# A change to a kernel

A Trainium2 kernel in Tile. Each change is traced through the code before it is run; then its result is given, and at the end why.

## The inputs

From the reference program:

~~~python
D_MODEL = 1024
BATCH = 1
SEQ = 1024
DEPTH = 1
GRID_W = 64
CTX_LEN = 256
LRU_WIDTH = 1024
LRU_HEADS = 8
LRU_HEAD_DIM = LRU_WIDTH // LRU_HEADS
LRU_C = 8.0
CONV_WIDTH = 4
CONV_PAD_LEFT = 2
CONV_PAD_RIGHT = CONV_WIDTH - 1 - CONV_PAD_LEFT
FOURIER_WIDTH = 512
FOURIER_GROUPS = 4
FOURIER_GROUP_DIM = FOURIER_WIDTH // FOURIER_GROUPS
N_BRANCHES = 2
IN_COLS = 2 * LRU_WIDTH + FOURIER_WIDTH + N_BRANCHES * D_MODEL
D_FF = 4 * D_MODEL
N_MOD = 6
EPS = 1e-6
POS_MAX_PERIOD = 10000.0
kernel_name = "hybrid_rglru_fnet_dit_block"
_drawn_inputs = setup_inputs
def setup_inputs(seed: int = 0) -> dict:
    key = jax.random.key(seed)
    ks = jax.random.split(key, 24)
    f32 = jnp.float32
    nrm = lambda k, shape, fan_in: jax.random.normal(k, shape, f32) * (fan_in ** -0.5)
    u = jax.random.uniform(ks[12], (DEPTH, 2, LRU_WIDTH), f32, minval=0.9, maxval=0.999)
    s = u ** (1.0 / LRU_C)
    lam = jnp.log(s) - jnp.log1p(-s)
    return {
        "x": jax.random.normal(ks[0], (BATCH, SEQ, D_MODEL), f32),
        "c": jax.random.normal(ks[1], (BATCH, D_MODEL), f32),
        "ctx": jax.random.normal(ks[2], (BATCH, CTX_LEN, D_MODEL), f32),
        "c_ctx": jax.random.normal(ks[3], (D_MODEL,), f32),
        "w_mod": nrm(ks[4], (DEPTH, D_MODEL, N_MOD * D_MODEL), D_MODEL),
        "b_mod": 0.01 * jax.random.normal(ks[5], (DEPTH, N_MOD * D_MODEL), f32),
        "g_mix": 1.0 + 0.05 * jax.random.normal(ks[6], (DEPTH, D_MODEL), f32),
        "w_in": nrm(ks[7], (DEPTH, D_MODEL, IN_COLS), D_MODEL),
        "conv_w": nrm(ks[8], (DEPTH, CONV_WIDTH, LRU_WIDTH), CONV_WIDTH),
        "conv_b": 0.01 * jax.random.normal(ks[9], (DEPTH, LRU_WIDTH), f32),
        "w_a": nrm(ks[10], (DEPTH, 2, LRU_HEADS, LRU_HEAD_DIM, LRU_HEAD_DIM), LRU_HEAD_DIM),
        "b_a": 0.01 * jax.random.normal(ks[11], (DEPTH, 2, LRU_WIDTH), f32),
        "w_x": nrm(ks[13], (DEPTH, 2, LRU_HEADS, LRU_HEAD_DIM, LRU_HEAD_DIM), LRU_HEAD_DIM),
        "b_x": 0.01 * jax.random.normal(ks[14], (DEPTH, 2, LRU_WIDTH), f32),
        "lam": lam,
        "w_lru_out": nrm(ks[15], (DEPTH, LRU_WIDTH, D_MODEL), LRU_WIDTH),
        "w_f_out": nrm(ks[16], (DEPTH, FOURIER_WIDTH, D_MODEL), FOURIER_WIDTH),
        "w_out": nrm(ks[17], (DEPTH, D_MODEL, D_MODEL), D_MODEL),
        "g_mlp": 1.0 + 0.05 * jax.random.normal(ks[18], (DEPTH, D_MODEL), f32),
        "w1": nrm(ks[19], (DEPTH, D_MODEL, D_FF), D_MODEL),
        "w2": nrm(ks[20], (DEPTH, D_FF, D_MODEL), D_FF),
        "g_final": 1.0 + 0.05 * jax.random.normal(ks[21], (D_MODEL,), f32),
    }
def setup_inputs(seed=0):
    import zlib
    import numpy as np
    out = dict(_drawn_inputs(seed))
    spreads = {}
    factors = {'conv_b': 4.135, 'b_a': 55.934, 'b_x': 22.208}
    for name, (base, spread) in spreads.items():
        noise = np.random.default_rng([zlib.crc32(name.encode()), seed]).standard_normal(out[name].shape)
        drawn = base * np.exp(spread * noise) if base else spread * noise
        out[name] = __import__('jax').numpy.asarray(drawn.astype(out[name].dtype))
    for name, factor in factors.items():
        out[name] = (out[name] * factor).astype(out[name].dtype)
    return out
~~~

## The kernel

This version passes the check below. Parts that the changes do not touch are left out, as marked.

~~~python
import math
from contextlib import ExitStack, contextmanager
import numpy as np
import concourse.bass as bass
import concourse.tile as tile
from concourse import mybir
from concourse._compat import with_exitstack
from concourse.masks import make_identity
F32 = mybir.dt.float32
F32R = mybir.dt.float32r
BF16 = mybir.dt.bfloat16
I32 = mybir.dt.int32
AF = mybir.ActivationFunctionType
ALU = mybir.AluOpType
P = 128
D = 1024
T = 1024
TC = 256
TL = T + TC
KT = 8
FF = 4096
HB = 512
NK = 258
PAGE = 1032
EPS = 1e-6
PRIO = 600
GC0 = math.sqrt(2.0 / math.pi)
GC1 = GC0 * 0.044715
V_C, V_CC, V_GMIX, V_GMLP, V_CW, V_CB, V_BA, V_BX, V_LAM = 0, 8, 16, 24, 32, 64, 72, 88, 104
V_SH1, V_SC1, V_SH2, V_SC2 = 120, 128, 136, 144
NV = 152
WIN_UY, WIN_UF, WIN_GA, WIN_GB = 8, 16, 20, 28
def f32(ap):
    return ap.bitcast(F32)
@with_exitstack
def block_kernel(es: ExitStack, tc: tile.TileContext, a, out):
    nc = tc.nc
    V, S, PE, G = nc.vector, nc.scalar, nc.tensor, nc.gpsimd
    dma = nc.sync.dma_start
    const = es.enter_context(tc.tile_pool(name="const", bufs=1))
    wp = es.enter_context(tc.tile_pool(name="wp", bufs=4))
    sm = es.enter_context(tc.tile_pool(name="sm", bufs=4))
    pg = es.enter_context(tc.tile_pool(name="pg", bufs=24))
    pools = {}
    def psum_pool(name, bufs):
        if "open" in pools:
            pools["open"].__exit__(None, None, None)
        pools["open"] = tc.tile_pool(name=name, bufs=bufs, space=bass.MemoryType.PSUM, reuse_waits="tile")
        pools["psum"] = pools["open"].__enter__()
    psum_pool("psum", 3)
    es.callback(lambda: pools["open"].__exit__(None, None, None))
    dram = es.enter_context(tc.tile_pool(name="dram", bufs=1, space=bass.MemoryType.DRAM))
    uid = [0]
    def nm(s):
        uid[0] += 1
        return f"{s}_{uid[0]}"
    def page(shape, dt=F32, pool=None, tag="s"):
        return (pool or pg).tile(shape, dt, tag=tag, name=nm("pg"))
    def mm_ps():
        return pools["psum"].tile([P, 1024], F32, tag="mm", name=nm("mm"))
    def sm_ps():
        return pools["psum"].tile([P, HB], F32, tag="sm", name=nm("smp"), bufs=2)
    def bank():
        return pools["psum"].tile([P, HB], F32, tag="bk", name=nm("bk"))
    def wr_tile():
        return wp.tile([P, 1024], F32, tag="wr", name=nm("wr"))
    def tiny(w, dt=F32):
        return sm.tile([P, 32], dt, tag="tiny", name=nm("tiny"), bufs=12)[:, 0:w]
    def split(src, hi, lo):
        return S.activation(hi, src, AF.Copy), V.tensor_tensor(lo, src, f32(hi), ALU.subtract)
    @contextmanager
    def after(*ops):
        with ExitStack() as st:
            for o in ops:
                st.enter_context(tc.issue_after(o.ins))
            yield
    class Stream:
        def __init__(self, items):
            self.items, self.raw, self.done, self.i = items, [], [], 0
        def take(self, prio=PRIO):
            if prio is not None:
                with tc.high_priority(offset=prio):
                    self.ahead()
            w = self.done[self.i]
            self.done[self.i] = None
            self.i += 1
            return w
        def ahead(self, split_to=None, load_to=None):
# ... lines 89 to 93 left out
            while len(self.done) < min(self.i + 3 if split_to is None else split_to, len(self.items)):
                j = len(self.done)
                r, shape = self.raw[j], self.items[j][1]
                h, l = (wp.tile([P, 1024], F32R, tag=t, name=nm(t), bufs=n)[:, 0:shape[1] * shape[2]]
# ... lines 98 to 114 left out
    def passes(w, x):
        return ((w[0], x[0]), (w[0], x[1]), (w[1], x[0]))
    ident = const.tile([P, P], F32, name="ident")
    make_identity(nc, ident)
    ones = const.tile([P, 1], F32, name="ones")
    V.memset(ones, 1.0)
    eps = const.tile([P, 1], F32, name="eps")
    V.memset(eps, EPS)
    pv = const.tile([P, NV], F32, name="pv")
    half = const.tile([P, 48], F32, name="half")
    def col(i, t=pv):
        return t[:, i:i + 1]
# ... lines 127 to 138 left out
        t2 = tiny(16)
# ... lines 140 to 143 left out
    silu = const.tile([P, 16], F32, name="silu")
    gb = const.tile([P, 16], F32, name="gb")
    lneg = const.tile([P, 16], F32, name="lneg")
    lhalf = const.tile([P, 16], F32, name="lhalf")
    def prep_lam():
        lam = pv[:, V_LAM:V_LAM + 16]
        ab, z, d, s2, acc = tiny(16), tiny(16), tiny(16), tiny(16), tiny(16)
        V.scalar_tensor_tensor(ab, lam, -1.0, lam, ALU.mult, ALU.max)
        S.activation(z, ab, AF.Exp, scale=-1.0)
# ... lines 153 to 164 left out
        V.tensor_scalar(lhalf, acc, -2.0, None, ALU.mult)
    def rstd(ss):
        r = tiny(ss.shape[1])
        S.activation(r, ss, AF.Sqrt, scale=1.0 / D, bias=eps)
        V.reciprocal(r, r)
        return r
    def square_sum(src, dst):
        j = sm.tile([P, 1024], BF16, tag="jk", name=nm("jk"), bufs=2)
        S.activation(j[:, 0:src.shape[1]], src, AF.Square, accum_out=dst)
    ga_d = dram.tile([KT, P, T], F32, name="ga_d")
    z_d = dram.tile([KT, P, T], F32, name="z_d")
    gt_d = dram.tile([2, D], F32, name="gt_d")
    gyb_d = dram.tile([KT, P, T], F32, name="gyb_d")
    x2_d = dram.tile([KT, P, D], F32, name="x2_d")
    act_d = dram.tile([FF // P, P, T], F32, name="act_d")
    mod = const.tile([P, 64], F32, name="mod")
    M_SH1, M_GS1, M_SHC, M_GSC, M_SH2, M_GS2 = 0, 8, 16, 24, 32, 40
    gacc, nacc = const.tile([P, D], F32, name="gacc"), [0]
    def gemv_load(kp, new):
        wm = [new([P, 2, 4 * P]) for _ in range(4)]
        for i in range(4):
            dma(wm[i], a["wm0"][kp, :, 2 * i:2 * i + 2, :])
        return wm
    def gemv_acc(wm, which, acc=None, ks=range(KT)):
        if acc is None:
            acc = gacc[:, 4 * P * (nacc[0] % 2):4 * P * (nacc[0] % 2 + 1)]
            nacc[0] += 1
        for k in ks:
            sc = col(8 * which + k, silu)
            w = wm[k // 2][:, k % 2, :]
            if k == 0:
                V.tensor_scalar(acc, w, sc, None, ALU.mult)
            else:
                V.scalar_tensor_tensor(acc, w, sc, acc, ALU.mult, ALU.add)
        return acc
    def gemv_cols(kp, which, acc, ps=None):
        ps = sm_ps() if ps is None else ps
        for j in range(4):
            PE.matmul(ps[:, j:j + 1], acc[:, P * j:P * (j + 1)], ones, start=True, stop=True)
        b, kt = (M_SH1, M_SHC)[which] + 2 * kp, 2 * kp
        d = mod[:, b + 8:b + 10]
        V.tensor_tensor(mod[:, b:b + 2], ps[:, 0:4:2], pv[:, V_SH1 + kt:V_SH1 + kt + 2], ALU.add)
        V.tensor_tensor(d, ps[:, 1:4:2], pv[:, V_GMIX + kt:V_GMIX + kt + 2], ALU.mult)
        V.tensor_tensor(d, d, gb[:, kt:kt + 2], ALU.add)
    class Gemvs:
        def __init__(self):
            self.order, self.k, self.acc = [1, 2, 0, 3], 0, gacc
        def steps(self, n, last=None):
            if self.k == KT:
                self.reduce()
            with after(*([last] if last else [])):
                for k in range(self.k, self.k + n):
                    w = wr_tile()
                    dma(w, a["wm1"][k, :, self.order[0] * D:(self.order[0] + 1) * D])
                    if k == 0:
                        V.tensor_scalar(self.acc, w, col(k, silu), None, ALU.mult)
                    else:
                        V.scalar_tensor_tensor(self.acc, w, col(k, silu), self.acc, ALU.mult, ALU.add)
                    self.k = k + 1
        def reduce(self):
            c0 = self.order.pop(0)
            self.k = 0
            if c0 in (0, 3):
                self.rows(c0 // 3)
            else:
                self.cols(c0)
        def rows(self, i):
            br = wr_tile()
            dma(br[0:1], a["brow"][i:i + 1])
            for h in range(2):
                s = slice(h * HB, (h + 1) * HB)
                ps = sm_ps()
                PE.matmul(ps[0:1], ones, self.acc[:, s], start=True, stop=True)
                V.tensor_tensor(br[0:1, s], br[0:1, s], ps[0:1], ALU.add)
            dma(gt_d[i:i + 1], br[0:1])
        def cols(self, c0):
            ps = sm_ps()
            for k in range(KT):
                PE.matmul(ps[:, k:k + 1], self.acc[:, k * P:(k + 1) * P], ones, start=True, stop=True)
            if c0 == 1:
                V.tensor_tensor(mod[:, M_SH2:M_SH2 + 8], ps[:, 0:8], pv[:, V_SH2:V_SH2 + 8], ALU.add)
            else:
                d = mod[:, M_GS2:M_GS2 + 8]
                V.tensor_tensor(d, ps[:, 0:8], pv[:, V_GMLP:V_GMLP + 8], ALU.mult)
                V.tensor_tensor(d, d, gb[:, 8:16], ALU.add)
# ... lines 250 to 252 left out
    a64 = const.tile([P, 2, 2, NK], F32R, tag="gt", name="a64")
    def lat_mm(ps, w, k):
        for i, (l, r) in enumerate(passes(w, hT[k])):
            for h in range(2):
                PE.matmul(ps[:, h * HB:(h + 1) * HB], l[:, k, :], r[:, h * HB:(h + 1) * HB],
                          start=k == 0 and i == 0, stop=k == KT - 1 and i == 2)
    def mm_lat(prio=PRIO):
        w = weights.take(prio)
        ps = mm_ps()
        for k in range(KT):
            lat_mm(ps, w, k)
        return ps
    with tc.tile_pool(name="xp", bufs=16, reuse_waits="tile") as xp:
        def xpage(shape, dt=F32):
            return page(shape, dt, xp, "x")
# ... lines 268 to 291 left out
        def add_pos(i):
            V.tensor_tensor(xs[i][:, 0:HB], xs[i][:, 0:HB], pos[i], ALU.add)
            V.tensor_tensor(xs[i][:, HB:D], xs[i][:, HB:D], ec2, ALU.add)
            square_sum(xs[i], ss[:, i:i + 1])
            rs.append(tiny(1))
            S.activation(rs[i], ss[:, i:i + 1], AF.Sqrt, scale=1.0 / D, bias=eps)
        def normalise(i):
            V.reciprocal(rs[i], rs[i])
            if i % 2 == 0 or i == KT - 1:
                S.activation(xs[i], xs[i], AF.Copy, scale=rs[i])
            else:
                V.tensor_scalar(xs[i], xs[i], rs[i], None, ALU.mult)
        def transposed(kt):
            pss = [sm_ps() for _ in range(2)]
            for h in range(2):
                for i in range(4):
                    PE.transpose(pss[h][:, i * P:(i + 1) * P], xs[4 * h + i][:, kt * P:(kt + 1) * P], ident)
            return pss
        def modulate(kt, pss, between=None):
            hf = xpage([P, T])
            for h in range(2):
                s = slice(h * HB, (h + 1) * HB)
                S.activation(hf[:, s], pss[h], AF.Identity, scale=col(M_GS1 + kt, mod), bias=col(M_SH1 + kt, mod))
                if between:
                    split(hf[:, s], *(t[:, s] for t in hT[kt]))
                    between(h)
            if not between:
                split(hf, *hT[kt])
# ... lines 320 to 343 left out
            def uf_mm(kt, gs=range(3)):
                for g in gs:
                    lat_mm(psf[g], wuf[g], kt)
# ... lines 347 to 366 left out
        def merge_gate(m, new=xpage):
            ps = mm_lat()
            g = new([P, T])
            S.activation(g, ps, AF.Tanh, scale=0.5)
            dma(ga_d[m], g)
        dcs = sm.tile([P, 130], F32, tag="dcs", name="dcs", bufs=1)
        dma(dcs, a["dcs"])
        dch = sm.tile([P, 130], F32R, tag="dch", name="dch", bufs=1)
        dcl = sm.tile([P, 130], F32R, tag="dcl", name="dcl", bufs=1)
        split(dcs, dch, dcl)
        tab = []
        def load_tab(i):
            r = page([P, 2, 2, NK], F32, xp, "x")
            dma(r, a["tab"][i])
            h, l = page([P, 2, 2, NK], F32R, xp, "x"), page([P, 2, 2, NK], F32R, xp, "x")
            split(r, h, l)
            tab.append((h, l, r))
        e256 = sm.tile([P, 2, 2], F32, tag="e256", name="e256", bufs=1)
        pq = [[page([P, 4, 256], F32R, xp, "x") for _ in range(2)] for _ in range(2)]
        p64 = sm.tile([P, 4, 4], F32, tag="p64", name="p64", bufs=1)
        def fourier_in(psu):
            u = xpage([P, T])
            S.activation(u, psu, AF.Copy)
            return u
# ... lines 391 to 421 left out
        def load_ctx():
            sc_ = tiny(2)
            for i in range(2):
                xt = xpage([P, D])
                dma(xt, a["ctx"][i * P:(i + 1) * P])
                square_sum(xt, sc_[:, i:i + 1])
                xcn.append(xt)
            r = rstd(sc_)
            for i in range(2):
                S.activation(xcn[i], xcn[i], AF.Copy, scale=r[:, i:i + 1])
        def ctx_in(kt):
            ps = sm_ps()
            for i in range(2):
                PE.transpose(ps[:, i * P:(i + 1) * P], xcn[i][:, kt * P:(kt + 1) * P], ident)
            hf = sm.tile([P, TC], F32, tag="jk", name=nm("hfc"), bufs=2)
            S.activation(hf, ps[:, 0:TC], AF.Identity, scale=col(M_GSC + kt, mod), bias=col(M_SHC + kt, mod))
            split(hf, hC[kt // 4][0][:, kt % 4, :], hC[kt // 4][1][:, kt % 4, :])
# ... lines 439 to 462 left out
        es256 = sm.tile([P, 3], F32, tag="es256", name="es256", bufs=1)
        V.tensor_copy(es256[:, 0:2], pse[:, 0:2])
        V.tensor_copy(es256[0:4, 2:3], pse[0:4, 2:3])
        ps = mm_ps()
# ... lines 467 to 495 left out
    with tc.tile_pool(name="lp", bufs=14, reuse_waits="tile") as lp:
        def lt(dt=F32, n=TL):
            return lp.tile([P, n], dt, tag="l" if n == TL else "t", name=nm("l"), bufs=12 if n == TL else 2)
        def conv(hd):
            w = weights.take()
            ps, pc = mm_ps(), sm_ps()
            for k in range(KT):
                lat_mm(ps, w, k)
                for i, (l, r) in enumerate(passes(w, hC[k // 4])):
                    PE.matmul(pc[:, 0:TC], l[:, k, :], r[:, k % 4, :],
                              start=k == 0 and i == 0, stop=k == KT - 1 and i == 2)
            with tc.high_priority(offset=150):
                return conv_out(hd, ps, pc)
        def conv_out(hd, ps, pc):
            xc = lt()
            for src, o0, n in ((ps, 0, T), (pc, T, TC)):
                dst = xc[:, o0:o0 + n]
                S.activation(dst, src[:, 0:n], AF.Identity, scale=col(V_CW + 16 + hd), bias=col(V_CB + hd))
                for k, d0, d1, s0 in ((0, 2, n, 0), (1, 1, n, 0), (3, 0, n - 1, 1)):
                    V.scalar_tensor_tensor(dst[:, d0:d1], src[:, s0:s0 + d1 - d0], col(V_CW + 8 * k + hd),
                                           dst[:, d0:d1], ALU.mult, ALU.add)
            xh, xl = lt(F32R), lt(F32R)
            split(xc, xh, xl)
            return xc, xh, xl
# ... lines 520 to 563 left out
        def gelu_out(hd, y):
            ps = mm_lat(PRIO if hd + 1 < KT else None)
            t = lt(n=T)
            S.activation(t, ps, AF.Square, scale=math.sqrt(GC1))
            V.scalar_tensor_tensor(t, t, GC0, ps, ALU.add, ALU.mult)
            S.activation(t, t, AF.Tanh)
            V.scalar_tensor_tensor(t, t, 1.0, ps, ALU.add, ALU.mult)
            V.scalar_tensor_tensor(t, t, 0.5, y, ALU.mult, ALU.mult)
            if hd + 1 < KT:
                dma(z_d[hd], t)
            return t
        def fourier_out(m):
# ... lines 576 to 597 left out
            U, W = uv
# ... lines 599 to 624 left out
        def load_z(k):
            hi, lo = page([P, T], F32R), page([P, T], F32R)
            r = wr_tile()
            dma(r, z_d[k])
            split(r, hi, lo)
            return hi, lo
# ... lines 631 to 644 left out
        hi, lo = page([P, T], F32R), page([P, T], F32R)
        split(t, hi, lo)
        zlast = (hi, lo)
    with tc.tile_pool(name="yp", bufs=17, reuse_waits="tile") as yp:
        def ypage(shape, dt=F32):
            return page(shape, dt, yp, "y")
        z += [load_z(k) for k in range(4, KT - 1)]
        z.append(zlast)
        gt = const.tile([P, D], F32, tag="gt", name="gt1")
        dma(gt, gt_d[0].partition_broadcast(P))
        def load_split(src, hi, lo, gate=None):
            r = wr_tile()[:, 0:src.shape[1]]
            dma(r, src)
            if gate is not None:
                V.tensor_tensor(r, r, gate, ALU.mult)
            split(r, hi, lo)
        def load_wo(dh, k):
            s = slice(dh * HB, (dh + 1) * HB)
            t = (page if dh else ypage)([P, 2, HB], F32R)
            load_split(a["w_out"][k * P:(k + 1) * P, s], t[:, 0], t[:, 1])
            return t
        merged, wo = [], [[], []]
        def merge_mm(ps, w, k0, k1):
            for k in range(k0, k1):
                for i, (l, r) in enumerate(passes(w, z[k])):
                    for h in range(2):
                        PE.matmul(ps[:, h * HB:(h + 1) * HB], l[:, k, :], r[:, h * HB:(h + 1) * HB],
                                  start=k == 0 and i == 0, stop=k == KT - 1 and i == 2)
        def merge_out(m, ps):
            gm, gy = (wr_tile() for _ in range(2))
            dma(gm, ga_d[m])
            dma(gy, gyb_d[m])
            V.scalar_tensor_tensor(gm, gm, 1.0, ps, ALU.add, ALU.mult)
            V.tensor_tensor(gy, gy, gm, ALU.add)
            pool = page if m < 4 else ypage
            merged.append([pool([P, 2, HB], F32R) for _ in range(2)])
            for h, t in enumerate(merged[m]):
                src = gy[:, h * HB:(h + 1) * HB]
                S.activation(t[:, 0], src, AF.Copy, scale=0.5)
                V.scalar_tensor_tensor(t[:, 1], src, 0.5, f32(t[:, 0]), ALU.mult, ALU.subtract)
        pss, ws = [mm_ps() for _ in range(2)], [weights.take() for _ in range(2)]
        for k0, k1 in ((0, 4), (4, 8)):
            for ps, w in zip(pss, ws):
                merge_mm(ps, w, k0, k1)
        for m in range(KT):
            if m >= 2:
                pss.append(mm_ps())
                merge_mm(pss[m], weights.take(), 0, KT)
            merge_out(m, pss[m])
            if m >= 4:
                wo[0] += [load_wo(0, 2 * (m - 4) + k) for k in range(2)]
        x2 = [page([P, D]) for _ in range(KT)]
        h2 = [[None] * KT for _ in range(2)]
        ss2 = tiny(8)
        xn = [None] * KT
        def norm_tile(i):
            square_sum(x2[i], ss2[:, i:i + 1])
            r = rstd(ss2[:, i:i + 1])
            xn[i] = ypage([P, D])
            V.tensor_scalar(xn[i], x2[i], r, None, ALU.mult)
            dma(x2_d[i], x2[i])
        def norm_block(kt, h, dst, on_vector, ps):
            for i in range(4):
                PE.transpose(ps[:, i * P:(i + 1) * P], xn[4 * h + i][:, kt * P:(kt + 1) * P], ident)
            if on_vector:
                V.tensor_scalar(dst, ps, col(M_GS2 + kt, mod), col(M_SH2 + kt, mod), ALU.mult, ALU.add)
            else:
                S.activation(dst, ps, AF.Identity, scale=col(M_GS2 + kt, mod), bias=col(M_SH2 + kt, mod))
        hf, tb = [], {n: [None] * 4 for n in ("b11", "b21", "b22", "t1", "t2", "t3", "t4")}
        def norm_half0():
            for k in range(4):
                hf.append(page([P, 2, HB]))
                for j in range(2):
                    norm_block(k + 4 * j, 0, hf[k][:, j], j == 1, sm_ps())
                    t = ypage([P, 2, HB], F32R)
                    split(hf[k][:, j], t[:, 0], t[:, 1])
                    tb[("b11", "b21")[j]][k] = (t[:, 0], t[:, 1])
        def half1_sums(k):
            g, t12, t34 = ypage([P, 2, HB]), *(wr_tile().rearrange("p (a b) -> p a b", b=HB) for _ in range(2))
            for j in range(2):
                norm_block(k + 4 * j, 1, g[:, j], False, bank())
            b11, b21, b12, b22 = hf[k][:, 0], hf[k][:, 1], g[:, 0], g[:, 1]
            G.tensor_tensor(t34[:, 0], b22, b12, ALU.subtract)
            V.tensor_tensor(t12[:, 0], b12, b11, ALU.subtract)
            V.tensor_tensor(t12[:, 1], b22, t12[:, 0], ALU.subtract)
            G.tensor_tensor(t34[:, 1], b21, t12[:, 1], ALU.subtract)
            return b22, t12, t34
        def half1_split(k, b22, t12, t34):
            t = page([P, 2, HB], F32R)
            split(b22, t[:, 0], t[:, 1])
            tb["b22"][k] = (t[:, 0], t[:, 1])
            for src, names in ((t12, ("t1", "t2")), (t34, ("t3", "t4"))):
                hi, lo = page([P, 2, HB], F32R), page([P, 2, HB], F32R)
                split(src, hi, lo)
                for j, n in enumerate(names):
                    tb[n][k] = (hi[:, j], lo[:, j])
        def out_mm(ps, dh, i, k0, k1):
            for k in range(k0, k1):
                m = [merged[k][i // 4][:, j, i % 4 * P:(i % 4 + 1) * P] for j in range(2)]
                for j, (l, r) in enumerate(passes(m, (wo[dh][k][:, 0], wo[dh][k][:, 1]))):
                    PE.matmul(ps, l, r, start=k == 0 and j == 0, stop=k == KT - 1 and j == 2)
        NE = 4
        class Pair:
            def __init__(self, n):
                self.n, self.w, self.f2 = n, {}, None
            def load(self):
                self.r = [wr_tile() for _ in range(2)]
                for j, r in enumerate(self.r):
                    dma(r, a["w1"][2 * self.n + j])
            def early_load(self):
                self.r0 = page([P, 2 * HB])
                dma(self.r0, a["w1"][2 * self.n])
            def early_top(self, new):
                self.put(self.r0, ("a11", "a12"), new([P, 2 * HB], F32R), new([P, 2 * HB], F32R))
            def put(self, src, names, hi, lo):
                split(src, hi, lo)
                for j, n in enumerate(names):
                    self.w[n] = tuple(t[:, j * HB:(j + 1) * HB] for t in (hi, lo))
            def hl(self):
                return tuple(wp.tile([P, 1024], F32R, tag=t, name=nm(t), bufs=3) for t in ("wh", "wl"))
            def top(self):
                self.put(self.r[0], ("a11", "a12"), *self.hl())
            def sums13(self):
                self.x = [(ypage if self.n else page)([P, 2 * HB]) for _ in range(2)]
                (a11, a12), (a21, a22) = ([r[:, j * HB:(j + 1) * HB] for j in range(2)] for r in self.r)
                self.q = a11, a12, a21, a22
                V.tensor_tensor(self.x[0][:, 0:HB], a21, a22, ALU.add)
                V.tensor_tensor(self.x[1][:, 0:HB], a11, a21, ALU.subtract)
            def sums24(self):
                a11, a12, a21, a22 = self.q
                V.tensor_tensor(self.x[0][:, HB:], self.x[0][:, 0:HB], a11, ALU.subtract)
                V.tensor_tensor(self.x[1][:, HB:], a12, self.x[0][:, HB:], ALU.subtract)
            def s12(self):
                self.put(self.x[0], ("s1", "s2"), *self.hl())
            def s34(self):
                self.put(self.x[1], ("s3", "s4"), *self.hl())
            def last(self):
                t = ypage([P, 2 * HB], F32R)
                self.put(self.q[3], ("a22",), t[:, 0:HB], t[:, HB:])
            def mm(self, ps, wn, tn, first):
                for k in range(4):
                    w = [t[:, k * P:(k + 1) * P] for t in self.w[wn]]
                    for i, (l, r) in enumerate(passes(w, tb[tn][k])):
                        PE.matmul(ps, l, r, start=first and k == 0 and i == 0, stop=k == 3 and i == 2,
                                  skip_group_check=not first)
            def p1(self, new=page):
                self.A = bank()
                self.mm(self.A, "a11", "b11", True)
                self.f1 = new([P, T])
                self.e = None if self.n < NE else ypage([P, 2 * HB])
                self.p = self.f1[:, HB:] if self.e is None else self.e[:, 0:HB]
                S.activation(self.p, self.A, AF.Copy)
            def p2(self):
                self.mm(self.A, "a12", "b21", False)
                S.activation(self.f1[:, 0:HB], self.A, AF.Relu)
            def p6(self):
                self.B = bank()
                self.e = ypage([P, 2 * HB]) if self.e is None else self.e
                self.mm(self.B, "s2", "t2", True)
                V.tensor_tensor(self.e[:, HB:], self.p, self.B, ALU.add)
            def p5(self):
                self.C = bank()
                self.mm(self.C, "s1", "t1", True)
            def p7(self):
                self.f2 = page([P, T]) if self.f2 is None else self.f2
                self.mm(self.B, "s3", "t3", False)
                V.tensor_tensor(self.f2[:, HB:], self.p, self.B, ALU.add)
                V.tensor_tensor(self.f2[:, HB:], self.f2[:, HB:], self.C, ALU.add)
            def p4(self):
                self.mm(self.B, "a22", "t4", False)
            def out4(self):
                V.tensor_tensor(self.f2[:, 0:HB], self.p, self.B, ALU.add)
                self.put_out(self.f2, 1)
            def p3(self):
                self.mm(self.C, "s4", "b22", False)
            def out3(self):
                V.tensor_tensor(self.f1[:, HB:], self.e[:, HB:], self.C, ALU.add)
                self.put_out(self.f1, 0)
            def put_out(self, t, j):
                V.scalar_tensor_tensor(t, t, 0.0, t, ALU.max, ALU.mult)
                dma(act_d[2 * self.n + j], t)
        NP = FF // P // 2
        pr = [Pair(n) for n in range(NP)]
        def first_pair():
            with tc.high_priority(offset=PRIO):
                pr[0].load()
                pr[0].top()
                pr[0].sums13()
                pr[0].sums24()
                pr[0].s12()
                pr[0].s34()
                pr[0].last()
        for i in range(KT):
            dma(x2[i], a["x"][i * P:(i + 1) * P])
        for dh in range(2):
            s = slice(dh * HB, (dh + 1) * HB)
            pss = []
            def out_ps():
                t = mm_ps()
                pss.extend([t[:, 0:HB], t[:, HB:2 * HB]])
# ... lines 845 to 849 left out
            for i in range(KT):
# ... lines 851 to 854 left out
                g = sm.tile([P, HB], F32, tag="jk", name=nm("g"), bufs=2)
                if dh == 0:
                    pos = page([P, D])
                    dma(pos, a["pos"][i * P:(i + 1) * P])
                    V.tensor_tensor(x2[i], x2[i], pos, ALU.add)
                    if i % 2 == 0:
                        gv.steps(1)
                    if i >= 2:
                        wo[1].append(load_wo(1, i - 2))
                    if i == KT - 1:
                        wo[1] += [load_wo(1, k) for k in (6, 7)]
                with tc.high_priority(offset=150 if dh else 0):
                    V.tensor_tensor(g, pss[i], gt[:, s], ALU.mult)
                    V.tensor_tensor(x2[i][:, s], x2[i][:, s], g, ALU.add)
                if dh == 1:
                    norm_tile(i)
# ... lines 871 to 873 left out
            if dh == 0:
                gv.reduce()
        gt2 = const.tile([P, D], F32, tag="gt", name="gt2")
        dma(gt2, gt_d[1].partition_broadcast(P))
        def halves(ps):
            return ps[:, 0:HB], ps[:, HB:2 * HB]
        def finish(i, r=None):
            if r is None:
                square_sum(x2[i], ssf[:, i:i + 1])
                r = rstd(ssf[:, i:i + 1])
            V.scalar_tensor_tensor(x2[i], x2[i], r, gfin, ALU.mult, ALU.mult)
            dma(out[i * P:(i + 1) * P], x2[i])
        def tail():
            i, psl = mlp2.last
            hs = (slice(0, HB), slice(HB, D))
            xg = ypage([P, D])
            st, rp = tiny(2), tiny(1)
            square_sum(x2[i - 1], ssf[:, i - 1:i])
            S.activation(rp, ssf[:, i - 1:i], AF.Sqrt, scale=1.0 / D, bias=eps)
            for h, s in enumerate(hs):
                V.tensor_tensor(xg[:, s], psl[h], gt2[:, s], ALU.mult)
                V.tensor_tensor(x2[i][:, s], x2[i][:, s], xg[:, s], ALU.add)
                square_sum(x2[i][:, s], st[:, h:h + 1])
                V.tensor_tensor(xg[:, s], x2[i][:, s], gfin[:, s], ALU.mult)
                if h == 0:
                    V.reciprocal(rp, rp)
                    finish(i - 1, rp)
            V.tensor_tensor(ssf[:, i:i + 1], st[:, 0:1], st[:, 1:2], ALU.add)
            r = tiny(1)
            S.activation(r, ssf[:, i:i + 1], AF.Sqrt, scale=1.0 / D, bias=eps)
            V.reciprocal(r, r)
            S.activation(xg[:, hs[1]], xg[:, hs[1]], AF.Copy, scale=r)
            V.tensor_scalar(xg[:, hs[0]], xg[:, hs[0]], r, None, ALU.mult)
            for s in hs[::-1]:
                dma(out[i * P:(i + 1) * P, s], xg[:, s])
        class Mlp2:
            CHUNKS, NPL = ((0, 5), (5, 5), (10, 4)), 2
            SRC = {"x": (0, 0, 1, 1), "y": (1, 0, 0, 1), "z": (1, 1, 0, 0), "w": (0, 1, 1, 0)}
            RING = ("wr",) * 4 + ("y",) * 6 + ("wh", "wl") * 3 + ("s",)
            PAGE = "_yyxzwy"
            ACC = ((0, 0), (1, 1), (0, 1), (0, 1), (1, 1), (0, 0), (1, 0))
            ON, SUB = (2, 3, 4, 6), (2, 4)
            def __init__(self):
                self.units = [(c, u) for c in range(len(self.CHUNKS)) for u in range(7)]
                self.src = [{n: [None] * g for n in "xyzw"} for _, g in self.CHUNKS]
                self.op, self.ps, self.acc, self.slot, self.pl, self.last = {}, {}, {}, 0, [], None
            def ring(self):
                tag = self.RING[self.slot % len(self.RING)]
                self.slot += 1
                if tag in ("y", "s"):
                    return (ypage if tag == "y" else page)([P, 2 * HB], F32R)
                return wp.tile([P, 2 * HB], F32R, tag=tag, name=nm(tag), bufs=4 if tag == "wr" else 3)
            def load(self, c, names, new=page, ks=None):
                n0, g = self.CHUNKS[c]
                for k in ks or range(g):
                    for n in names:
                        r, ca, cb, d = self.SRC[n]
                        t = self.src[c][n][k] = new([P, 2 * HB])
                        self.load_act(t, c, k, r, ca)
                        f = 2 * (n0 + k) + cb
                        dma(t[:, HB:], a["w2"][f * P:(f + 1) * P, d * HB:(d + 1) * HB])
            def load_act(self, t, c, k, r, ca):
                dma(t[:, 0:HB], act_d[2 * (self.CHUNKS[c][0] + k) + ca][:, r * HB:(r + 1) * HB])
            def split(self, i, ks=None):
                if i >= len(self.units):
                    return
                c, u = self.units[i]
                p, op = self.src[c], self.op.setdefault(i, [])
                for k in ks or range(self.CHUNKS[c][1]):
                    hi, lo = self.ring(), self.ring()
                    if u == 0:
                        split(p["x"][k][:, 0:HB], hi[:, 0:HB], lo[:, 0:HB])
                        split(p["z"][k][:, HB:], hi[:, HB:], lo[:, HB:])
                    else:
                        split(p[self.PAGE[u]][k], hi, lo)
                    op.append((hi, lo))
            def sums(self, i):
                if i >= len(self.units):
                    return
                c, u = self.units[i]
                for k in range(self.CHUNKS[c][1] if 1 <= u <= 5 else 0):
                    x, y, z, w = (self.src[c][n][k] for n in "xyzw")
                    (xl, _), (yl, yr), (zl, zr), (wl, wr) = map(halves, (x, y, z, w))
                    if u == 1:
                        V.tensor_tensor(y, y, z, ALU.add)
                    elif u == 2:
                        V.tensor_tensor(y, y, x, ALU.subtract)
                    elif u == 3:
                        V.tensor_tensor(xl, wl, yl, ALU.subtract)
                    elif u == 4:
                        V.tensor_tensor(zl, zl, yl, ALU.subtract)
                        V.tensor_tensor(zr, yr, zr, ALU.subtract)
                    elif u == 5:
                        V.tensor_tensor(yr, wr, yr, ALU.subtract)
                        self.load_act(y, c, k, 1, 1)
            def mm(self, i):
                c, u = self.units[i]
                self.ps[i] = self.ps[i - 2] if u in self.ON else [mm_ps() for _ in range(2)]
                op, t = self.op.pop(i), [h for ps in self.ps[i] for h in halves(ps)]
                for k, hl in enumerate(op):
                    for j in range(4):
                        m = [q[:, j * P:(j + 1) * P] for q in hl]
                        for n, (l, r) in enumerate(passes(m, [q[:, HB:] for q in hl])):
                            PE.matmul(t[j], l, r, start=u not in self.ON and k == 0 and n == 0,
                                      stop=k == len(op) - 1 and n == 2, skip_group_check=u in self.ON)
            def evac(self, i):
                if i < 0:
                    return
                c, u = self.units[i]
                d = self.ACC[u]
                for j, ps in enumerate(self.ps[i]):
                    if (d, j) not in self.acc:
                        t = self.acc[d, j] = ypage([P, 2 * HB])
                        S.activation(t, ps, AF.Copy, scale=-1.0 if u in self.SUB else 1.0)
                    else:
                        t = self.acc[d, j]
                        V.tensor_tensor(t, t, ps, ALU.subtract if u in self.SUB else ALU.add)
            def begin(self):
                with tc.high_priority(offset=PRIO):
                    self.load(0, "xz", ypage, range(3))
                    self.load(0, "xz", page, range(3, 5))
                    self.load(0, "y")
            def plain(self, f):
                ra, rw = page([P, T]), page([P, D])
                dma(ra, act_d[f])
                dma(rw, a["w2"][f * P:(f + 1) * P])
                t = [page([P, T], F32R) for _ in range(4)]
                split(ra, t[0], t[1])
                split(rw, t[2], t[3])
                self.pl.append((t[:2], t[2:]))
            def run(self):
                nu, last = len(self.units), len(self.CHUNKS) - 1
                f0 = 2 * sum(self.CHUNKS[-1])
                for i, (c, u) in enumerate(self.units):
                    self.evac(i - 1)
                    if u >= 3 and c < last:
                        self.load(c + 1, "xzyw"[u - 3])
                    self.split(i + 1)
                    self.sums(i + 2)
                    if u >= 3 and c == last:
                        self.plain(f0 + u - 3)
                    self.mm(i)
                for j in range(KT):
                    tag = ("wr",) * 4 + ("wh", "wl") * 2
                    x2[j] = wp.tile([P, D], F32, tag=tag[j], name=nm("x2"), bufs=4 if j < 4 else 3)
                    dma(x2[j], x2_d[j])
                dma(gfin, a["g_final"].partition_broadcast(P))
                self.evac(nu - 1)
                hs = (slice(0, HB), slice(HB, D))
                for i in (KT - 1, *range(KT)):
                    z = [self.acc[(i // 4, h), i % 4 // 2][:, i % 2 * HB:(i % 2 + 1) * HB] for h in range(2)]
                    if i == KT - 1 and not self.last:
                        self.last = i, None
                        for h, s in enumerate(hs):
                            V.tensor_tensor(z[h], z[h], gt2[:, s], ALU.mult)
                            V.tensor_tensor(x2[i][:, s], x2[i][:, s], z[h], ALU.add)
                        continue
                    if i < KT - 1:
                        ps, t = mm_ps(), ypage([P, D])
                        self.plain_mm(halves(ps), i, (0, 1))
                        for h, s in enumerate(hs):
                            V.tensor_tensor(t[:, s], z[h], ps[:, s], ALU.add)
                        V.tensor_tensor(t, t, gt2, ALU.mult)
                        V.tensor_tensor(x2[i], x2[i], t, ALU.add)
                    else:
                        self.last = i, [mm_ps()[:, 0:HB] for _ in range(2)]
                        for h in range(2):
                            self.plain_mm(self.last[1], i, (h,))
                    if 0 < i < KT - 1:
                        finish(i - 1)
                tail()
            def plain_mm(self, ps, i, hs):
                for f, (av, wv) in enumerate(self.pl):
                    for j, (l, r) in enumerate(passes([t[:, i * P:(i + 1) * P] for t in av], wv)):
                        for h in hs:
                            PE.matmul(ps[h], l, r[:, h * HB:(h + 1) * HB],
                                      start=f == 0 and j == 0, stop=f == 2 * self.NPL - 1 and j == 2)
        ssf, gfin, mlp2 = tiny(8), gacc, Mlp2()
        psum_pool("banks", 8)
        with tc.manual_schedule(engines={mybir.EngineType.PE, mybir.EngineType.DVE, mybir.EngineType.Activation}):
            pr[1].early_load()
            pr[1].early_top(page)
            pr[0].p1()
            h1 = [half1_sums(0)]
            pr[2].early_load()
            pr[0].p2()
            pr[1].p1()
            pr[2].early_top(page)
            h1.append(half1_sums(1))
            half1_split(0, *h1[0])
            pr[3].early_load()
            pr[1].p2()
            pr[2].p1()
            pr[3].early_top(ypage)
            h1.append(half1_sums(2))
            half1_split(1, *h1[1])
            pr[2].p2()
            pr[3].p1(ypage)
            h1.append(half1_sums(3))
            half1_split(2, *h1[2])
            pr[3].p2()
            pr[1].load()
            half1_split(3, *h1[3])
            pr[1].sums13()
            for n in range(NP):
                c, nx, early = pr[n], pr[n + 1] if n + 1 < NP else None, n < NE
                if n > NE:
                    c.p1()
                    pr[n - 1].out4()
                if n == 0 or not early:
                    c.p6()
                if n and early:
                    pr[n - 1].out3()
                if nx:
                    nx.sums24()
# ... lines 1089 to 1091 left out
                else:
                    c.f2 = page([P, T])
                    mlp2.begin()
                if n + 1 == NE:
                    nx.top()
                c.p7()
                if early:
                    if n + 1 < NE:
                        nx.p6()
                        nx.s34()
                        nx.last()
                    else:
                        nx.p1()
                    c.p4()
                    c.p3()
# ... lines 1107 to 1109 left out
                else:
# ... lines 1111 to 1114 left out
                    c.out3()
                if nx and n + 1 >= NE:
                    nx.s34()
                    nx.last()
                if n + 2 < NP:
                    pr[n + 2].load()
                    pr[n + 2].sums13()
                if not early:
                    c.p4()
            mlp2.load(0, "w")
            mlp2.split(0, range(2))
            pr[NP - 1].out4()
            mlp2.split(0, range(2, 5))
            mlp2.sums(1)
            psum_pool("psum2", 4)
            mlp2.run()
def _sincos(pos, dim):
    half = dim // 2
    freqs = np.exp(np.float32(-math.log(10000.0)) * np.arange(half, dtype=np.float32) / np.float32(half))
    ang = pos.astype(np.float32)[:, None] * freqs[None, :].astype(np.float32)
    return np.concatenate([np.sin(ang), np.cos(ang)], axis=-1).astype(np.float32)
def _tables():
    c = {}
    c["er"] = _sincos(np.arange(16), 512)
    ec = _sincos(np.arange(64), 512)
    c["pos"] = np.concatenate([np.repeat(c["er"], 64, 0), np.tile(ec, (16, 1))], 1)
# ... lines 1141 to 1163 left out
def _pages(w):
    k, n = w.shape
    return w.reshape(k // P, P, n // P, P).transpose(2, 1, 0, 3)
# ... lines 1167 to 1186 left out
    wr = np.concatenate([np.zeros_like(wf[:, 0:1]), wf[:, :64:-1]], 1)
# ... lines 1188 to 1195 left out
def kernel(**inputs):
# ... lines 1197 to 1201 left out
    for n, v in arrays.items():
        feed[f"in_{n}"] = v
        aps[n] = nc.dram_tensor(f"in_{n}", v.shape, mybir.dt.from_np(v.dtype), kind="ExternalInput").ap()
    out = nc.dram_tensor("out", (T, D), F32, kind="ExternalOutput").ap()
# ... lines 1206 to 1210 left out
~~~

## The check

Each version is built for the chip and then run in the instruction-level simulator with its race detector on. The run must end, and the outputs must be finite and agree with the reference within bounds. A version can fail by a data race, a semaphore race, a deadlock, NaN or inf, wrong values, a read of memory that it has not written, or a refusal by the build. The simulator fills memory that was never written with NaN and refuses most reads of bytes that still belong to an earlier tile. Tile gives a tile its slot at its first write; tiles of one tag take their slots in the order in which the code first writes them, while other ready work may be reordered; a deadlock over slots is found when the kernel is built.

## Change 1, to the kernel above

~~~diff
--- before.py
+++ after.py
@@ -729,15 +729,16 @@
             V.tensor_tensor(t12[:, 1], b22, t12[:, 0], ALU.subtract)
             G.tensor_tensor(t34[:, 1], b21, t12[:, 1], ALU.subtract)
             return b22, t12, t34
-        def half1_split(k, b22, t12, t34):
-            t = page([P, 2, HB], F32R)
-            split(b22, t[:, 0], t[:, 1])
-            tb["b22"][k] = (t[:, 0], t[:, 1])
-            for src, names in ((t12, ("t1", "t2")), (t34, ("t3", "t4"))):
-                hi, lo = page([P, 2, HB], F32R), page([P, 2, HB], F32R)
-                split(src, hi, lo)
-                for j, n in enumerate(names):
-                    tb[n][k] = (hi[:, j], lo[:, j])
+        def half1_split(k, b22, t12, t34, part):
+            if part == 1:
+                t = page([P, 2, HB], F32R)
+                split(b22, t[:, 0], t[:, 1])
+                tb["b22"][k] = (t[:, 0], t[:, 1])
+            src, names = ((t12, ("t1", "t2")), (t34, ("t3", "t4")))[part]
+            hi, lo = page([P, 2, HB], F32R), page([P, 2, HB], F32R)
+            split(src, hi, lo)
+            for j, n in enumerate(names):
+                tb[n][k] = (hi[:, j], lo[:, j])
         def out_mm(ps, dh, i, k0, k1):
             for k in range(k0, k1):
                 m = [merged[k][i // 4][:, j, i % 4 * P:(i % 4 + 1) * P] for j in range(2)]
@@ -877,35 +878,11 @@
         dma(gt2, gt_d[1].partition_broadcast(P))
         def halves(ps):
             return ps[:, 0:HB], ps[:, HB:2 * HB]
-        def finish(i, r=None):
-            if r is None:
-                square_sum(x2[i], ssf[:, i:i + 1])
-                r = rstd(ssf[:, i:i + 1])
+        def finish(i):
+            square_sum(x2[i], ssf[:, i:i + 1])
+            r = rstd(ssf[:, i:i + 1])
             V.scalar_tensor_tensor(x2[i], x2[i], r, gfin, ALU.mult, ALU.mult)
             dma(out[i * P:(i + 1) * P], x2[i])
-        def tail():
-            i, psl = mlp2.last
-            hs = (slice(0, HB), slice(HB, D))
-            xg = ypage([P, D])
-            st, rp = tiny(2), tiny(1)
-            square_sum(x2[i - 1], ssf[:, i - 1:i])
-            S.activation(rp, ssf[:, i - 1:i], AF.Sqrt, scale=1.0 / D, bias=eps)
-            for h, s in enumerate(hs):
-                V.tensor_tensor(xg[:, s], psl[h], gt2[:, s], ALU.mult)
-                V.tensor_tensor(x2[i][:, s], x2[i][:, s], xg[:, s], ALU.add)
-                square_sum(x2[i][:, s], st[:, h:h + 1])
-                V.tensor_tensor(xg[:, s], x2[i][:, s], gfin[:, s], ALU.mult)
-                if h == 0:
-                    V.reciprocal(rp, rp)
-                    finish(i - 1, rp)
-            V.tensor_tensor(ssf[:, i:i + 1], st[:, 0:1], st[:, 1:2], ALU.add)
-            r = tiny(1)
-            S.activation(r, ssf[:, i:i + 1], AF.Sqrt, scale=1.0 / D, bias=eps)
-            V.reciprocal(r, r)
-            S.activation(xg[:, hs[1]], xg[:, hs[1]], AF.Copy, scale=r)
-            V.tensor_scalar(xg[:, hs[0]], xg[:, hs[0]], r, None, ALU.mult)
-            for s in hs[::-1]:
-                dma(out[i * P:(i + 1) * P, s], xg[:, s])
         class Mlp2:
             CHUNKS, NPL = ((0, 5), (5, 5), (10, 4)), 2
             SRC = {"x": (0, 0, 1, 1), "y": (1, 0, 0, 1), "z": (1, 1, 0, 0), "w": (0, 1, 1, 0)}
@@ -916,7 +893,7 @@
             def __init__(self):
                 self.units = [(c, u) for c in range(len(self.CHUNKS)) for u in range(7)]
                 self.src = [{n: [None] * g for n in "xyzw"} for _, g in self.CHUNKS]
-                self.op, self.ps, self.acc, self.slot, self.pl, self.last = {}, {}, {}, 0, [], None
+                self.op, self.ps, self.acc, self.slot, self.pl = {}, {}, {}, 0, []
             def ring(self):
                 tag = self.RING[self.slot % len(self.RING)]
                 self.slot += 1
@@ -1020,14 +997,8 @@
                 dma(gfin, a["g_final"].partition_broadcast(P))
                 self.evac(nu - 1)
                 hs = (slice(0, HB), slice(HB, D))
-                for i in (KT - 1, *range(KT)):
+                for i in range(KT):
                     z = [self.acc[(i // 4, h), i % 4 // 2][:, i % 2 * HB:(i % 2 + 1) * HB] for h in range(2)]
-                    if i == KT - 1 and not self.last:
-                        self.last = i, None
-                        for h, s in enumerate(hs):
-                            V.tensor_tensor(z[h], z[h], gt2[:, s], ALU.mult)
-                            V.tensor_tensor(x2[i][:, s], x2[i][:, s], z[h], ALU.add)
-                        continue
                     if i < KT - 1:
                         ps, t = mm_ps(), ypage([P, D])
                         self.plain_mm(halves(ps), i, (0, 1))
@@ -1037,11 +1008,12 @@
                         V.tensor_tensor(x2[i], x2[i], t, ALU.add)
                     else:
                         self.last = i, [mm_ps()[:, 0:HB] for _ in range(2)]
-                        for h in range(2):
+                        for h, s in enumerate(hs):
+                            V.tensor_tensor(z[h], z[h], gt2[:, s], ALU.mult)
+                            V.tensor_tensor(x2[i][:, s], x2[i][:, s], z[h], ALU.add)
                             self.plain_mm(self.last[1], i, (h,))
-                    if 0 < i < KT - 1:
+                    if i:
                         finish(i - 1)
-                tail()
             def plain_mm(self, ps, i, hs):
                 for f, (av, wv) in enumerate(self.pl):
                     for j, (l, r) in enumerate(passes([t[:, i * P:(i + 1) * P] for t in av], wv)):
@@ -1054,26 +1026,30 @@
             pr[1].early_load()
             pr[1].early_top(page)
             pr[0].p1()
+            pr[2].early_load()
+            pr[1].p1()
             h1 = [half1_sums(0)]
-            pr[2].early_load()
+            pr[2].early_top(page)
+            half1_split(0, *h1[0], 0)
             pr[0].p2()
-            pr[1].p1()
-            pr[2].early_top(page)
+            pr[2].p1()
+            pr[3].early_load()
             h1.append(half1_sums(1))
-            half1_split(0, *h1[0])
-            pr[3].early_load()
+            pr[3].early_top(page)
+            half1_split(1, *h1[1], 0)
             pr[1].p2()
-            pr[2].p1()
-            pr[3].early_top(ypage)
+            pr[3].p1(ypage)
+            half1_split(0, *h1[0], 1)
             h1.append(half1_sums(2))
-            half1_split(1, *h1[1])
+            h1.append(half1_sums(3))
+            half1_split(2, *h1[2], 0)
             pr[2].p2()
-            pr[3].p1(ypage)
-            h1.append(half1_sums(3))
-            half1_split(2, *h1[2])
+            half1_split(3, *h1[3], 0)
+            half1_split(1, *h1[1], 1)
             pr[3].p2()
             pr[1].load()
-            half1_split(3, *h1[3])
+            for k in (2, 3):
+                half1_split(k, *h1[k], 1)
             pr[1].sums13()
             for n in range(NP):
                 c, nx, early = pr[n], pr[n + 1] if n + 1 < NP else None, n < NE
@@ -1128,6 +1104,21 @@
             mlp2.sums(1)
             psum_pool("psum2", 4)
             mlp2.run()
+        i, psl = mlp2.last
+        hs = (slice(0, HB), slice(HB, D))
+        xg = ypage([P, D])
+        st = tiny(2)
+        for h, s in enumerate(hs):
+            V.tensor_tensor(xg[:, s], psl[h], gt2[:, s], ALU.mult)
+            V.tensor_tensor(x2[i][:, s], x2[i][:, s], xg[:, s], ALU.add)
+            square_sum(x2[i][:, s], st[:, h:h + 1])
+            V.tensor_tensor(xg[:, s], x2[i][:, s], gfin[:, s], ALU.mult)
+        V.tensor_tensor(ssf[:, i:i + 1], st[:, 0:1], st[:, 1:2], ALU.add)
+        r = rstd(ssf[:, i:i + 1])
+        V.tensor_scalar(xg[:, hs[0]], xg[:, hs[0]], r, None, ALU.mult)
+        S.activation(xg[:, hs[1]], xg[:, hs[1]], AF.Copy, scale=r)
+        for s in hs:
+            dma(out[i * P:(i + 1) * P, s], xg[:, s])
 def _sincos(pos, dim):
     half = dim // 2
     freqs = np.exp(np.float32(-math.log(10000.0)) * np.arange(half, dtype=np.float32) / np.float32(half))
~~~

### Trace

1. The diff, hunk by hunk.
 - `half1_split` gains `part`. Part 0 splits `t12` into t1/t2. Part 1 splits `b22` and then `t34`. Tags touched: "s" and, through its sources, "wr" and "y".
 - `finish` loses its `r` argument, and `tail` is removed.
 - `Mlp2.__init__` no longer sets `self.last`.
 - `run` loops over `range(KT)`. The work of tile 7 on `z`, `gt2` and `x2` moves to the last trip, `finish(i - 1)` runs for every i above 0, and `tail()` is dropped.
 - The early schedule of pairs 0 to 3 is reordered: `half1_sums`, `half1_split`, `early_load`, `early_top`, `p1` and `p2`. Tags touched: "bk" banks, "wr", "s" and "y".
 - The former tail becomes straight code after the manual schedule, still inside the `yp` pool.

2. Hunk 1: do the three operand sets still get written under their names before they are read? Part 0 writes `tb["t1"][k]` and `tb["t2"][k]`. Part 1 writes `tb["b22"][k]`, `tb["t3"][k]` and `tb["t4"][k]`. In the schedule, part 0 is called for k = 0, 1, 2, 3 and part 1 for 0, 1 and then `for k in (2, 3)`. All of this precedes `for n in range(NP)`, where `p6` reads t2 and `p3` reads b22. The names are all filled. The engines are Activation and DVE on SBUF, as `split` writes them.

3. Hunks 2 to 4: is `mlp2.last` defined before use? `run` assigns `self.last = i, [mm_ps()[:, 0:HB] for _ in range(2)]` at i = 7, and the following `self.plain_mm(self.last[1], i, (h,))` and the later `i, psl = mlp2.last` read it. No test of `self.last` remains. It is defined in time.

4. Does every output tile get finished once? At i = 1 `finish(0)` runs, at i = 4 `finish(3)`, and at i = 7 `finish(6)`. The moved tail handles i = 7 in two halves. Tiles 0 to 7 are each stored once. For tile 7, `z[h]*gt2` is added to `x2[7]` before the tail adds `psl[h]*gt2`, the same sum as before. `st` columns 0 and 1 are each written by `accum_out` before the add reads them. `gfin` is loaded in `run` before its first use.

5. Is PSUM still held for the tail? `psum_pool("psum2", 4)` gives four slots of two banks, and the closing callback belongs to `es`, which ends after the tail. The two `mm_ps` tiles of `last` stay allocated until their DVE reads. The tail code is indented inside the `with ... as yp` body, so `ypage` is legal there.

6. Schedule hunk, banks: tag "bk" has `psum_pool("banks", 8)`. In order: A0 is 1 and A1 is 2, and `half1_sums(0)` takes two banks, making 4. `pr[0].p2` then evacuates A0, and A2 follows. The two banks of each `half1_sums` are released by the activations in that same call. Sums 2 and 3 come back to back with A2 and A3 live, at most 2 + 4 = 6. No shortage of banks arises there.

7. Are early operands in place? `pr[1].early_top(page)` precedes `pr[1].p1()`, `pr[2].early_load()` and `early_top` precede `pr[2].p1()`, and `pr[3].early_top(page)` precedes `pr[3].p1(ypage)`. `p2` reads "b21" from `norm_half0`, whose call is in unprinted lines, and its names do not change. These orders hold.

8. Slots of tag "wr": `wr_tile` is `wp.tile([P, 1024], F32, tag="wr")` in `wp` with `bufs=4`. Each `half1_sums` takes two, `t12` and `t34`. Do four slots suffice in the new order? First the old order, to fix the meaning of the count. Sums(0) makes 2 live and sums(1) makes 4. `half1_split(0)` leaves 2, sums(2) makes 4, `half1_split(1)` leaves 2, sums(3) makes 4, and `half1_split(2)` leaves 2. `pr[1].load()` then takes 2. The old order peaks at exactly 4, with the earlier `pr[0].r` read for the last time in `pr[0].last()`.

9. The new order by hand:
 - sums(0): t12_0, t34_0 → 2.
 - split(0, part 0): frees t12_0 → 1.
 - sums(1): t12_1, t34_1 → 3.
 - split(1, part 0): frees t12_1 → 2 (t34_0, t34_1).
 - split(0, part 1): frees t34_0 → 1 (t34_1).
 - sums(2): t12_2, t34_2 → 3.
 - sums(3): t12_3, t34_3 → 5 wanted against 4.

 The last free slot goes to t34_3, first written by `G.tensor_tensor(t34[:, 0], b22, b12, ...)`. Then `V.tensor_tensor(t12[:, 0], b12, b11, ...)` has no slot.

10. Could something release a slot before that DVE write? The live tiles are t34_1, t12_2, t34_2 and t34_3. t34_1 is last read by `half1_split(1, *h1[1], 1)`, after `pr[2].p2()`. t12_2 is last read by `half1_split(2, *h1[2], 0)`, the line after sums(3). t34_2 is last read in the `for k in (2, 3)` loop. t34_3 itself needs `t12[:, 1]` of sums(3). Each of these releases includes a `V.tensor_tensor` subtraction in `split`.

11. May DVE run that subtraction first? The calls sit under `tc.manual_schedule(engines={PE, DVE, Activation})`, which names DVE among the engines whose order the code sets. The subtraction of `half1_split(2, ..., 0)` is therefore behind the t12_3 write. Swapping which of t12_3 and t34_3 gets the free slot changes nothing: two slots are needed and one is free. The DVE write waits for a release that stands behind it on DVE.

12. Other tags briefly. Part 1 for k = 0 delays three "s" pages, and `early_top(page)` for pair 3 moves two tiles from "y" to "s". The total of "s" cannot be formed with the lines left out. It does not affect the "wr" cycle.

13. Weighing: the tail and the output loop hold up by steps 3 to 5. The fault of steps 9 to 11 is a slot cycle over tag "wr", set by the printed order and found while the kernel is built, before any data is computed. The remaining doubt is how strictly the manual schedule keeps DVE order. The forecast is a deadlock over "wr" slots at `half1_sums(3)`.

Verdict before the run: it deadlocks (chance of passing: 9 in 100).

### Result

The version deadlocked.

~~~text
DeadlockException: Deadlock detected!
Tile wr_889_6100 (needed by I-6115, InstTensorTensor from kernel.py::728) is waiting for a slot of tag 'wr' of pool 'wp' (bufs=4); all of that tag's slots are held by wr_871_6020, wr_884_6081, wr_885_6082, wr_890_6101.
If the tiles on a line above must be live at the same time, raise bufs= for their tag or give some of them another tag.
  line 1197, in kernel: with tile.TileContext(nc) as tc:
~~~

## Trying a fix

Steps 9 to 11 found this fault. The waiting `wr_889` is `t12` of `half1_sums(3)`. Of the holders, `wr_890` is its `t34`, `wr_884` and `wr_885` are `t12` and `t34` of sums 2, and `wr_871` is `t34` of sums 1. One release must precede the DVE write.

~~~diff
--- before.py
+++ after.py
@@ -1042,6 +1042,6 @@
             half1_split(0, *h1[0], 1)
             h1.append(half1_sums(2))
+            half1_split(2, *h1[2], 0)
             h1.append(half1_sums(3))
-            half1_split(2, *h1[2], 0)
             pr[2].p2()
             half1_split(3, *h1[3], 0)
~~~

With part 0 of split 2 first, `t34` of sums 1 and 2 hold two slots, so sums 3 reaches exactly four. Splits 3 and 1 then free two for `pr[1].load()`. The swap keeps the order of "s" pages; two are taken before `hf[3]` is freed, but the count by hand there is 17 of 24. Left-out lines could add to it, and the moved tail was never reached, so a hidden fault remains the main risk. Chance of passing: 86 in 100.

The patched version passed the check.

The run confirms that releasing `t12` of k=2 before `half1_sums(3)` breaks the cycle; the patched version was not run on a chip. The patch cures the fault by moving one call. It gives up the back-to-back placing of sums 2 and 3. The forecast's 17 of 24 "s" pages is a hand count that no run printed; the pass shows only no deadlock there. No printed place needs the same mending.

## Why change 1 failed

A tile of a full tag can be first written only after a release, and that release must not stand behind the waiting write on an engine whose order the code fixes. The slot limit comes from `bufs=4` and the message; the fixed DVE order is read from `tc.manual_schedule`. Before the change, each `half1_split(k, ...)` released both tiles of one k before a third pair was taken.

On a chip. The build stops while the instructions are being ordered, so no program exists and nothing reaches a chip.

The trace in hindsight. Step 9 decided the case, and its account of which tile takes the last slot fits the message. Step 10 holds.

One aside in step 11 is false: "Swapping which of t12_3 and t34_3 gets the free slot changes nothing". With `t12` of k=3 in that slot, only the Pool write of `t34` would wait, and `engines={PE, DVE, Activation}` does not name Pool. As the code reads, the subtraction of `half1_split(2, *h1[2], 0)` would then not stand behind the waiting write, and `t12` of k=2 could be released. The code writes `t34` first, so the forecast is not affected.

Step 13's doubt about how strictly the manual schedule keeps DVE order is answered for this case by the deadlock that the builder found. Step 12 left the "s" total open because lines are left out; the patched version keeps all those calls and builds, so no deadlock over "s" arises in its order. Step 7 leaned on the unprinted call of `norm_half0`. Steps 3 to 5 on the output tail also fit the pass. The trace named no second fault, and the run of the patched version showed none.

To carry over. When a change splits a release into parts or reorders calls under a manual schedule, recount the live tiles of each small tag call by call, and check that no release which a waiting first write needs depends on that write, through the fixed order of an engine or through data.
